# A change to a kernel

A Trainium2 kernel in raw Bass. Each change is traced through the code before it is run; then its result is given, and at the end why.

## The inputs

From the reference program:

~~~python
D_MODEL = 1024
BATCH = 1
SEQ = 512
DEPTH = 1
N_MIXERS = 2
RMS_EPS = 1e-6
DN_HEAD_DIM = 128
DN_HEADS = D_MODEL // DN_HEAD_DIM
DN_WIDTH = DN_HEADS * DN_HEAD_DIM
DN_CONV = 4
DN_CHUNK = 64
DN_IN = 4 * DN_WIDTH + 2 * DN_HEADS
SWA_HEAD_DIM = 64
SWA_HEADS = D_MODEL // SWA_HEAD_DIM
SWA_KV_HEADS = SWA_HEADS // 8
SWA_GROUP = SWA_HEADS // SWA_KV_HEADS
SWA_QKV = (SWA_HEADS + 2 * SWA_KV_HEADS) * SWA_HEAD_DIM
WINDOW = 128
SWA_BLOCK = WINDOW
NUM_BUCKETS = 32
MAX_DISTANCE = 128
D_FF = 4 * D_MODEL
N_DN_LAYERS = (DEPTH + N_MIXERS - 1) // N_MIXERS
N_SWA_LAYERS = DEPTH // N_MIXERS
NSA_HEADS = 8
NSA_KV_GROUPS = 2
NSA_HPG = NSA_HEADS // NSA_KV_GROUPS
NSA_HEAD_DIM = 64
NSA_WIDTH = NSA_HEADS * NSA_HEAD_DIM
NSA_KV_WIDTH = NSA_KV_GROUPS * NSA_HEAD_DIM
CMP_BLOCK = 32
CMP_STRIDE = 16
CMP_HIDDEN = 128
SLC_BLOCK = 64
SLC_TOPK = 16
WINDOW_2 = 512
N_BRANCH = 3
FORCED_SCORE = 1.0e4
MLA_HEADS = 8
MLA_NOPE_DIM = 64
MLA_ROPE_DIM = 32
MLA_V_DIM = 64
Q_BLOCK = 128
def setup_inputs(seed=0):
    out = dict(first_inputs(seed))
    for name, value in second_inputs(seed + 1).items():
        if name != "x":
            out[name + "_2"] = value
    return out
def setup_inputs(seed=0):
    import zlib
    import numpy as np
    out = dict(_drawn_inputs(seed))
    spreads = {}
    factors = {'norm_mix': 2.87,
     'norm_mlp': 3.322,
     'norm_final': 3.005,
     'dn_norm_w': 4.762,
     'ada_b_2': 8.0,
     'norm_g_2': 8.0,
     'cmp_pos_2': 8.0,
     'cmp_k_w1_2': 7.184,
     'cmp_k_w2_2': 6.742,
     'q_norm_g_2': 8.0,
     'w_q_up_2': 3.256,
     'kv_norm_g_2': 8.0,
     'final_norm_g_2': 2.818}
    for name, (base, spread) in spreads.items():
        noise = np.random.default_rng([zlib.crc32(name.encode()), seed]).standard_normal(out[name].shape)
        drawn = base * np.exp(spread * noise) if base else spread * noise
        out[name] = __import__('jax').numpy.asarray(drawn.astype(out[name].dtype))
    for name, factor in factors.items():
        out[name] = (out[name] * factor).astype(out[name].dtype)
    return out
~~~

## The kernel

This version passes the check below. Parts that the changes do not touch are left out, as marked.

~~~python
from contextlib import ExitStack
import numpy as np
import concourse.bass as bass
from concourse import mybir
P = 128
D = 1024
T = 512
KT = D // P
CH = T // P
H = 8
FF = 4 * D
QUARTERS = FF // D
EPS = 1e-6
# ... lines 14 to 20 left out
QH, DK = 8, 64
MN, MR = 64, 32
MD = MN + MR
CMP_BLOCK, CMP_STRIDE, CMP_HID = 32, 16, 128
NC = T // CMP_STRIDE - CMP_BLOCK // CMP_STRIDE + 1
NCP = 32
QW = QH * DK
AT_KC, AT_VC, AT_KS, AT_VS, AT_KW, AT_VW = (QW + P * n for n in range(6))
AT_GATE = QW + 6 * P
AT_Z = AT_GATE + 3 * QH
AT_CQ = AT_Z + QW
# ... lines 32 to 44 stand in the diff
NL = len(LEVELS)
def side_by_side(parts):
    cols, at, blocks = {}, 0, []
    for name, block in parts.items():
        cols[name] = (at, at + block.shape[1])
        at += block.shape[1]
        blocks.append(block)
    return np.ascontiguousarray(np.concatenate(blocks, axis=1).astype(np.float32)), cols
def shape_constants():
# ... lines 54 to 56 left out
    parts["mean"] = np.full((P, P), 1.0 / D)
# ... lines 58 to 63 left out
    parts["eps"] = np.tile(np.array([[EPS, 4 * EPS]]), (P, 1))
    return side_by_side(parts)
def shape_constants_2():
# ... lines 67 to 69 left out
    blk, t = np.arange(NCP)[None, None, :], (np.arange(CH) * P)[None, :, None] + i[:, None, None]
    seen = (blk * CMP_STRIDE + CMP_BLOCK - 1 <= t) & (blk < NC)
    parts["cmp_neg"] = np.where(seen, 0.0, NEG).reshape(P, -1)
    parts["cmp_one"] = (seen * 1.0).reshape(P, -1)
    for name, rows, first, width in (("rot", P, 0, 64), ("rot_m", P, 64, 32)):
# ... lines 75 to 80 left out
    for name, first, width in (("freq", 0, 64), ("freq_m", 64, 32)):
        half = width // 2
        inv = np.float32(10000.0) ** (-np.arange(half, dtype=np.float32) / np.float32(half))
        f = np.array([inv[(p - first) % width % half] if first <= p < (P if first == 0 else 96) else 0.0 for p in range(P)])
        parts[name] = f[:, None]
    return side_by_side(parts)
VEC_ROWS = {"norm_mix": KT, "norm_mlp": KT, "norm_final": KT, "norm_g_2": KT, "final_norm_g_2": KT,
            "ada_b_2": 3 * KT, "q_norm_g_2": 2, "kv_norm_g_2": 1, "dn_norm_w": 1, "c_2": KT}
VEC_AT, NVEC = {}, 0
# ... lines 90 to 92 left out
def build(nc, A, out, const_cols, const2_cols):
# ... lines 94 to 96 left out
    with ctx:
# ... lines 98 to 104 left out
        def sem(name):
            return ctx.enter_context(nc.semaphore(name))
# ... lines 107 to 115 left out
        K = {n: const[:, a:b] for n, (a, b) in const_cols.items()}
# ... lines 117 to 119 left out
        V = {n: vec[:, VEC_AT[n]:VEC_AT[n] + r] for n, r in VEC_ROWS.items()}
# ... lines 121 to 129 left out
        gates = sb("gates", [P, H, 4, CH])
# ... lines 131 to 150 left out
        inv = sb("inv", [P, CH, P])
# ... lines 152 to 172 left out
        K2 = {n: const2[:, a:b] for n, (a, b) in const2_cols.items()}
        q2T_at = place[0]
        q2T = sb("q2T", [P, 4, T])
        kT2_at = place[0]
        kT2 = [sb(f"kT2_{b}", [P, T]) for b in range(2)]
        v2 = [sb(f"v2_{b}", [P, CH, P]) for b in range(2)]
        table = sb("table", [P, 4, T])
        cn = sb("cn", [P, 3, T])
        krT_at = place[0]
        krT = sb("krT", [P, T])
# ... lines 183 to 186 left out
        kcr = sb("kcr", [P, 2, NCP])
        ktmp = sb("ktmp", [P, 3, 2, NCP])
        hid = sb("hid", [P, 2, 2, 2, NCP])
        hid4 = sb("hid4", [P, 2, 4, NCP])
# ... lines 191 to 197 left out
        w2c = sb("w2c", [P, 3, DK])
        small = place[0]
        raw = sb("raw", [P, 3, T])
        rcos = sb("rcos", [P, 2, T])
        rsin = sb("rsin", [P, T])
        csq = sb("csq", [P, 2, T])
# ... lines 204 to 217 left out
        csc = at("csc", [P, 2, T], F32, place[0] - 4 * T * 4)
# ... lines 219 to 221 left out
        prob = sb("prob", [P, 2, T])
        probT = sb("probT", [P, 2, T])
# ... lines 224 to 226 left out
        wv = sb("wv", [P, QH, DK])
# ... lines 228 to 249 left out
        ps = ctx.enter_context(nc.psum_tensor("ps", [P, 8, T], F32))
        U = [ps[:, 0, :], ps[:, 1, :]]
        s = {}
        for name in """const_in x_in vec_in vec_tr vec_col xtr xev out_done
# ... lines 254 to 256 left out
            conv0 conv1 tanh seq_ready ztanh z_ready dz_in g_col dps dexp dmask sqs ss_ps norm_dve norm_act
            kk_ps kn_ps low_ready attn_ready kside lev_ready inv_ps inv_ready q_zero q_ps q_ev r_ps vn_ps vb_ready
            mod_c mod_in mod_done c2_in pos_in cpos_in w2_in wv_in
            act_steps dve_steps pool_steps pe_steps
            z_th z_done xa_done q_staged at_s at_max at_neg at_exp at_t at_tev at_o at_inv at_coef at_done
            p_ps p_ev p_rot p_cos p_sin p_q
            w_ps w_ev mlp_relu mlp_f mlp_hi mlp_lo v_ps v_ev st_ps st_ready o_ps o1_ps o1_ev o_ready o_stat o_act o_scaled o_tr g_f g_hi g_lo res""".split():
            s[name] = sem(name)
        w_in = [sem(f"w_in{r}") for r in range(RING)]
        w1_in = [sem(f"w1_in{b}") for b in range(2)]
        wq_in = [sem(f"wq_in{b}") for b in range(2)]
# ... lines 268 to 282 stand in the diff
                    + [f"cos {n}" for n in ROPE] + [f"mix low {k}" for k in tiles],
            "dve": ["mod", "mod gain 1", "mod gain 2", "var 1", "var 2", "inv 2"]
# ... lines 285 to 295 stand in the diff
        def step_count(who, name):
            return STEPS[who].index(name) + 1
        def lane(who):
            count = [0]
            def done(ins, name):
                assert STEPS[who][count[0]] == name, (who, STEPS[who][count[0]], name)
                count[0] += 1
                ins.then_inc(s[who + "_steps"], 1)
            return done
        def after(eng, who, name):
            eng.wait_ge(s[who + "_steps"], step_count(who, name))
        def bc(col_ap, n):
            return col_ap.unsqueeze(2).broadcast_to([P, col_ap.shape[1], n])
        def bc_mid(block, n):
            return block.unsqueeze(1).broadcast_to([P, n, block.shape[1]])
# ... lines 311 to 321 left out
        SCALE, SCALE_M = DK ** -0.5, MD ** -0.5
        def seen_by(name):
            return K2[name].rearrange("p (q n) -> p q n", n=NCP).unsqueeze(2).broadcast_to([P, CH, 4, NCP])
        def by_head(t):
            return t.rearrange("p (q h n) -> p q h n", q=CH, n=NCP)
# ... lines 327 to 329 left out
        def level_halves(block, lv, odd):
            return block.rearrange("p (b o l) -> p b o l", o=2, l=lv)[:, :, odd, :]
        TURNS = [("q", 0), ("k", 0), ("rot", 0)]
        for i in range(16):
# ... lines 334 to 336 left out
            if i < 12 and i % 4 == 1:
                TURNS.append(("rot", i // 4 + 1))
        def turn_bank(what, i):
            return 2 + TURNS.index((what, i)) % 3
        def score_bank(i):
            return 2 + i % 3
        block = ctx.enter_context(nc.Block())
        @block.sync
        def _(sp):
# ... lines 346 to 360 left out
            def load(n, slot, src, cols=P, ks=KT):
                if not isinstance(n, int) or n >= RING:
                    sp.wait_ge(s["w_lo"], n - RING + 1)
                sp.dma_start(stage[:, slot, 0:ks, 0:cols], src).then_inc(w_in[slot], 16)
# ... lines 365 to 392 left out
            for half in range(2):
                sp.dma_start(cpos[0:CMP_BLOCK, half * DK:(half + 1) * DK], A["cmp_pos_2"][0]).then_inc(s["cpos_in"], 16)
            for n, name in enumerate(("k", "k", "v")):
                sp.dma_start(w2c[:, n], A[f"cmp_{name}_w2_2"][0]).then_inc(s["w2_in"], 16)
            first_col = {"kc": AT_KC, "vc": AT_VC, "gate": AT_GATE, "vs": AT_VS, "vw": AT_VW, "cq0": AT_CQ, "cq1": AT_CQ + P,
                         "ckv": AT_CKV, "kr": AT_KR - MN, "ks": AT_KS, "kw": AT_KW}
            for a, name in enumerate(TWO):
# ... lines 400 to 410 left out
                if a == 4:
                    after(sp, "dve", f"x normed {KT - 1}")
                    for w, name1 in enumerate(("k", "v")):
                        for half in range(2):
                            sp.dma_start(w1[w][half * DK:(half + 1) * DK],
                                         A[f"cmp_{name1}_w1_2"][0].rearrange("(l d) h -> d l h", d=DK)).then_inc(w1_in[w], 16)
# ... lines 417 to 449 left out
        def _(act):
            def split_hi(n, slot, cols=P, halves=0, ks=KT):
# ... lines 452 to 456 left out
                act.activation(whi[:, slot, 0:ks, 0:cols], stage[:, slot, 0:ks, 0:cols], ACT.Copy).then_inc(s["w_hi"], 1)
            def norm_squares(m, k):
                if m * KT + k >= 2:
                    act.wait_ge(s["n_stat"], m * KT + k - 1)
                act.activation(sqn[:, k % 2], xT[:, k], ACT.Square).then_inc(s["n_sq"], 1)
            def norm_rest(m):
                act.wait_ge(s["n_stat"], (m + 1) * KT)
                act.activation(rs[:, :], ps[:, 2, :], ACT.Sqrt, bias=K["eps"][:, 0:1]).then_inc(s["n_sqrt"], 1)
# ... lines 465 to 480 left out
            def tap0(h, seq):
# ... lines 482 to 485 left out
                act.activation(acc[:, :], ps[:, (0, 1, 1)[seq], :], ACT.Copy,
                               scale=convw[:, 9 + seq, bass.ds(h, 1)]).then_inc(s["conv0"], 1)
            def seq_tanh(h, seq):
                act.wait_ge(s["conv1"], (h * 3 + seq) * 3 + 3)
                act.activation(th[:, :], acc[:, :], ACT.Tanh, scale=0.5).then_inc(s["tanh"], 1)
            def squares(h, w, src):
# ... lines 492 to 494 left out
                act.activation(sq[:, w], src[:, :], ACT.Square).then_inc(s["sqs"], 1)
# ... lines 496 to 505 left out
            act.activation(dtb[:, 1, :], dtb[:, 1, :], ACT.Exp).then_inc(s["gate_act"], 1)
            act.wait_ge(s["ba_col"], 1)
            act.activation(gtmp[:, 0], batok[:, :, 0:H], ACT.Tanh, scale=0.5).then_inc(s["gate_act"], 1)
            act.wait_ge(s["gate_dve"], 2)
            act.activation(gtmp[:, 2], gtmp[:, 2], ACT.Exp, scale=-1.0).then_inc(s["gate_act"], 1)
            act.wait_ge(s["gate_act"], 3)
            act.activation(gtmp[:, 2], gtmp[:, 2], ACT.Ln, bias=1.0).then_inc(s["gate_act"], 1)
            act.wait_ge(s["gate_ps"], 1)
            for n in range(3):
                act.activation(gates[:, :, 1 + n, :].rearrange("p h c -> p c h"),
                               ps[:, 4, 32 * n:32 * n + 32].rearrange("p (c h) -> p c h", h=H),
                               ACT.Exp).then_inc(s["gate_ready"], 1)
            act.activation(cact[:, :], V["c_2"], ACT.Tanh, scale=0.5).then_inc(s["mod_c"], 1)
# ... lines 519 to 525 left out
            def norm_roots(h, col):
                act.wait_ge(s["norm_dve"], h * 5 + 2)
                act.activation(col[:, 2:4, :], col[:, 0:2, :], ACT.Sqrt).then_inc(s["norm_act"], 1)
# ... lines 529 to 543 left out
            def head(h, par, last):
# ... lines 545 to 566 left out
                for c in range(CH):
                    act.wait_ge(s["v_ps"], h * 4 + c + 1)
                    act.activation(vnew[:, c, :], ps[:, 3, 0:P], ACT.Copy).then_inc(s["v_ev"], 1)
                    if c:
# ... lines 571 to 573 left out
                        act.activation(o1[:, :], ps[:, 3, P:2 * P], ACT.Copy,
                                       scale=gates[:, bass.ds(h, 1), 1, c]).then_inc(s["o1_ev"], 1)
# ... lines 576 to 590 left out
                act.activation(th[:, :], ps[:, 0, :], ACT.Tanh, scale=0.5).then_inc(s["ztanh"], 1)
# ... lines 592 to 606 left out
            def squares1(m, k):
# ... lines 608 to 610 left out
                act.activation(nsq[:, k % 2], xT[:, k], ACT.Square).then_inc(s["n_sq"], 1)
# ... lines 612 to 615 left out
            act.activation(rs1[:, :], ps[:, 2, :], ACT.Sqrt, bias=K["eps"][:, 0:1]).then_inc(s["n_sqrt"], 1)
# ... lines 617 to 637 left out
            for k in range(KT):
                act.wait_ge(s["res"], QUARTERS * KT + k + 1)
                if k >= 2:
                    after(act, "pe", f"square sums {k - 2}")
                if k == 0:
                    act.wait_ge(s["mlp_f"], QUARTERS * KT)
                act.activation(nsq[:, k % 2], xT[:, k], ACT.Square)
                done(act.activation(relu[:, k % 2], xT[:, k], ACT.Square, scale=V["norm_final"][:, k:k + 1]), f"squares {k}")
            after(act, "dve", "var 2")
            done(act.activation(hf1[:, 1], hf1[:, 0], ACT.Sqrt), "root 2")
            done(act.activation(rs1[:, :], ps[:, 2, :], ACT.Sqrt, bias=K["eps"][:, 0:1]), "root 1")
            for k in range(KT):
                after(act, "dve", f"h {k}")
                done(act.activation(hhi[:, k], relu[:, k % 2], ACT.Identity, bias=mod[:, k:k + 1]), f"h high {k}")
            raw_of = {n: x % 3 for x, n in enumerate(AUX)}
            for a, name in enumerate(TWO):
                act.wait_ge(s["w_used"], U_TWO + a + 1)
                src = ps[:, (U_TWO + a) % 2, :]
                if name in ("kc", "vc"):
                    dst = (kcT, vcT)[a][:, :]
                elif name[0] == "c":
                    dst = cn[:, a - TWO.index("cq0")]
                else:
                    x = AUX.index(name)
                    if x >= 3:
                        after(act, "dve", f"post {AUX[x - 3]}")
                    dst = raw[:, x % 3]
                done(act.activation(dst, src, ACT.Copy), f"ev {name}")
                split_hi(U_TWO + a + RING, (U_TWO + a) % RING)
# ... lines 667 to 697 stand in the diff
                act.wait_ge(s["at_neg"], n + 1)
                if i >= 2:
                    act.wait_ge(s["at_t"], n - 1)
                    act.wait_ge(s["at_inv"], n - 1)
                act.activation(prob[:, i % 2, 0:keys], ps[:, bank, 0:keys], ACT.Exp, scale=exp_scale,
                               bias=aneg[:, i % 2:i % 2 + 1], accum_out=asum[:, i % 2:i % 2 + 1]).then_inc(s["at_exp"], 1)
            def turned(i, n, keys):
# ... lines 705 to 707 left out
                act.activation(probT[:, i % 2, 0:keys], ps[:, 5 + i % 2, 0:keys], ACT.Copy).then_inc(s["at_tev"], 1)
            def attend(first, count, exp_scale, between, bank_of=score_bank):
                for i in range(count + 2):
# ... lines 711 to 713 left out
                    if i >= 2:
                        turned(i - 2, first + i - 2, ((i - 2) % 4 + 1) * P)
            with act.Fori(0, 2) as j:
                act.wait_ge(s["at_done"], j * 32 + 1)
                for par in range(2):
                    act.activation(qh[:, par:par + 1], q2T[:, bass.ds(j * 2 + par, 1), :], ACT.Copy)\
                        .then_inc(s["q_staged"], 1)
                def between(i):
                    if i % 8 == 1 and i > 1:
# ... lines 723 to 726 left out
                        act.activation(zth[:, :], ps[:, u % 2, :], ACT.Tanh, scale=0.5).then_inc(s["z_th"], 1)
                        split_hi(j * 4 + U_Z + RING + u, u, halves=16)
                attend(j * 32, 32, SCALE, between)
            def mix_high(k):
                after(act, "dve", f"mixed {k}")
                done(act.activation(hhi[:, k], gated[:, k % 2], ACT.Copy), f"mix high {k}")
            for k in range(KH):
                mix_high(k)
            after(act, "pe", "latent values")
            done(act.activation(v_mla[:, :, :], ps[:, 0:4, :], ACT.Copy), "latent values")
# ... lines 737 to 767 left out
        def _(pool):
# ... lines 769 to 790 left out
                pool.tensor_tensor(gd[:, :, :], bc_mid(K[("after", "upto")[w]], CH), bc(gcol[:, :], P), ALU.mult)\
# ... lines 792 to 847 left out
            for a, name in enumerate(TWO):
                split_lo(U_TWO + a + RING, (U_TWO + a) % RING)
                if a == 0:
                    after(pool, "dve", f"x normed {KT - 1}")
                    done(pool.memset(xb[:, :, :, :], 0.0), "window zero")
                    pool.memset(kcr[:, :, :], 0.0)
                    done(pool.memset(vbd[:, :, :, :], 0.0), "block zero")
                if name in ROPE:
                    r = ROPE.index(name)
                    after(pool, "act", f"ev {name}")
                    if r == 0:
# ... lines 859 to 866 stand in the diff
                for u in range(4):
                    split_lo(j * 4 + U_Z + RING + u, u)
            def mix_low(k):
                after(pool, "act", f"mix high {k}")
                done(pool.tensor_tensor(hlo[:, k], gated[:, k % 2], hhi[:, k], ALU.subtract), f"mix low {k}")
            for k in range(KH):
                mix_low(k)
            with pool.Fori(0, 2) as j:
                for hh in range(4):
# ... lines 876 to 880 left out
                    if hh:
                        split_lo(j * 4 + U_OUT2 + RING + hh - 1, hh - 1, ks=KH)
                split_lo(j * 4 + U_OUT2 + RING + 3, 3, ks=KH)
            for k in range(KH, KT):
                mix_low(k)
            for m in range(KT - RING):
                split_lo(U_OUT2 + KT + m + RING, m % RING, ks=KH)
        @block.vector
        def _(dve):
# ... lines 890 to 894 left out
            dve.tensor_scalar(V["dn_norm_w"], V["dn_norm_w"], 0.5, None, ALU.mult).then_inc(s["half_ready"], 1)
            def norm(m, gain):
                dve.wait_ge(s["n_sqrt"], m + 1)
                dve.reciprocal(rr[:, :], rs[:, :]).then_inc(s["n_rstd"], 1)
# ... lines 899 to 904 left out
            norm(0, V["norm_mix"])
# ... lines 906 to 911 left out
            def silu2(h, seq, dst):
                dve.wait_ge(s["tanh"], h * 3 + seq + 1)
# ... lines 914 to 940 left out
            def gate(h, n):
                return gates[:, bass.ds(h, 1), n, :].rearrange("p a c -> p (a c)")
            def norms(h, col):
# ... lines 944 to 947 left out
                dve.reciprocal(col[:, 0:2, :], col[:, 0:2, :]).then_inc(s["norm_dve"], 1)
                dve.wait_ge(s["norm_dve"], h * 5 + 2)
                dve.tensor_tensor(col[:, 4, :], gate(h, 0), col[:, 1, :], ALU.mult).then_inc(s["norm_dve"], 1)
                dve.wait_ge(s["norm_dve"], h * 5 + 3)
                dve.tensor_tensor(col[:, 5, :], col[:, 4, :], gate(h, 1), ALU.mult).then_inc(s["norm_dve"], 1)
# ... lines 953 to 979 left out
            def out_scale(h, col):
                dve.wait_ge(s["o_act"], h + 1)
                dve.reciprocal(col[:, 10, :], col[:, 9, :]).then_inc(s["o_stat"], 1)
# ... lines 983 to 1003 left out
            def head(h, par, last):
# ... lines 1005 to 1023 left out
                dve.tensor_tensor(kdec[:, :, :], kn, bc(gate(h, 2), P), ALU.mult).then_inc(s["kside"], 1)
# ... lines 1025 to 1109 left out
            dve.reciprocal(rr1[:, :], rs1[:, :]).then_inc(s["n_rstd"], 1)
# ... lines 1111 to 1172 left out
            for k in range(KT):
                done(dve.scalar_tensor_tensor(out=xT[:, k], in0=xT[:, k], scalar=V["norm_final"][:, k:k + 1],
                                              in1=rr1[:, :], op0=ALU.mult, op1=ALU.mult), f"x normed {k}")
            dve.wait_ge(s["c2_in"], 16)
            dve.tensor_copy(identb[:, :], K["ident"])
            done(dve.tensor_copy(negb[:, :], K2["causal"]), "bf16")
# ... lines 1179 to 1186 left out
            dve.tensor_scalar(ang[:, 0], turn[:, 0], K2["freq"], None, ALU.mult)
            tab(dve.tensor_scalar(ang[:, 1], turn[:, 0], K2["freq_m"], None, ALU.mult))
# ... lines 1189 to 1200 left out
            after(dve, "pe", "positions turned")
            done(dve.tensor_copy(cposT[:, :], ps[:, 7, P:P + CMP_BLOCK]), "positions")
            def window(w, src):
                after(dve, "act", ("ev kc", "ev vc")[w])
                after(dve, "dve", "positions")
                after(dve, "pool", "window zero") if w == 0 else after(dve, "pe", "hidden k")
                for g in range(2):
                    for half in range(2):
                        r, cut = slice(g * DK, (g + 1) * DK), slice(half * CMP_STRIDE, (half + 1) * CMP_STRIDE)
                        ins = dve.tensor_tensor(xb[r, cut, g, 0:NC], windows(src[r, :], half),
                                                cposT[r, cut].unsqueeze(2).broadcast_to([DK, CMP_STRIDE, NC]), ALU.add)
                done(ins, ("window k", "window v")[w])
            def aux_bank(name):
                return ps[:, 2 + AUX.index(name) % 2, :]
            after(dve, "pe", "aux gate")
            done(dve.tensor_copy(gate2[:, :, :], aux_bank("gate")[:, 0:CH * 3 * QH].rearrange("p (c n) -> p c n", c=CH)),
                 "post gate")
            for b, name in enumerate(("vs", "vw")):
                after(dve, "pe", f"aux {name}")
                done(dve.tensor_copy(v2[b][:, :, :], aux_bank(name).rearrange("p (c n) -> p c n", c=CH)), f"post {name}")
# ... lines 1221 to 1232 stand in the diff
                if last:
                    after(dve, "dve", last)
                after(dve, "pe", f"aux {name}")
                after(dve, "act", "tables")
                done(dve.tensor_tensor(rsin[rows_, :], aux_bank(name)[rows_], table[rows_, 2 if name == "kr" else 0], ALU.mult),
                     f"sin {name}")
                after(dve, "dve", f"sin {name}")
                after(dve, "pool", f"cos {name}")
                done(dve.tensor_tensor(dst[rows_], rcos[rows_, r % 2], rsin[rows_, :], ALU.add), f"post {name}")
            def hidden(w):
                after(dve, "act", f"tanh {'kv'[w]}")
# ... lines 1244 to 1266 stand in the diff
            after(dve, "pool", "block zero")
            for g in range(2):
                for h in range(4):
                    r = slice(h * NCP, (h + 1) * NCP)
                    ins = dve.tensor_scalar(vbd[r, g, h], ps[r, 6, 2 * NCP + g * DK:2 * NCP + (g + 1) * DK], 0.5, None,
                                            ALU.mult)
            done(ins, "block values")
            def at_blocks(n):
# ... lines 1275 to 1280 stand in the diff
            after(dve, "dve", "kc sin")
            done(dve.tensor_tensor(kcr[:, :, 0:NC], ktmp[:, 1, :, 0:NC], ktmp[:, 2, :, 0:NC], ALU.add), "kc rotated")
            after(dve, "pe", "block scores")
            for g in range(2):
                for c in range(CH):
                    ins = dve.scalar_tensor_tensor(out=by_head(csc[:, g])[:, c], in0=by_head(ps[:, 4 + g, :])[:, c],
                                                   scalar=SCALE, in1=seen_by("cmp_neg")[:, c], op0=ALU.mult, op1=ALU.add)
            done(ins, "scaled")
            scores = csc[:, :, :].rearrange("p g (r n) -> p (g r) n", n=NCP)
            after(dve, "dve", "scaled")
            done(dve.tensor_reduce(csm[:, 0], scores, AX.X, ALU.max), "max")
            after(dve, "dve", "max")
            done(dve.tensor_tensor(scores, scores, bc(csm[:, 0], NCP), ALU.subtract), "less max")
            after(dve, "act", "block exp")
            done(dve.tensor_reduce(csm[:, 1], scores, AX.X, ALU.add), "sum")
            after(dve, "dve", "sum")
            for g in range(2):
                ins = dve.tensor_tensor(by_head(csc[:, g]), by_head(csc[:, g]), seen_by("cmp_one"), ALU.mult)
            done(ins, "seen")
            done(dve.reciprocal(csm[:, 2], csm[:, 1]), "sum inv")
            after(dve, "dve", "sum inv")
            after(dve, "dve", "gates")
            done(dve.tensor_tensor(csm[:, 3].rearrange("p (g q h) -> p g q h", g=2, q=CH),
                                   csm[:, 2].rearrange("p (g q h) -> p g q h", g=2, q=CH),
                                   gate2[:, :, :].rearrange("p q (g h b) -> p g q h b", g=2, b=3)[:, :, :, :, 0], ALU.mult),
# ... lines 1306 to 1311 stand in the diff
                dve.wait_ge(s["at_s"], n + 1)
                if i >= 2:
                    dve.wait_ge(s["at_exp"], n - 1)
                c = slice(i % 2, i % 2 + 1)
                dve.tensor_reduce(amax[:, c], ps[:, bank, 0:keys], AX.X, ALU.max).then_inc(s["at_max"], 1)
                dve.wait_ge(s["at_max"], n + 1)
                dve.tensor_scalar(aneg[:, c], amax[:, c], -exp_scale, None, ALU.mult).then_inc(s["at_neg"], 1)
            def attend(first, count, exp_scale, weigh, combine, between, bank_of=score_bank):
                for i in range(count + 3):
# ... lines 1321 to 1323 left out
                    if 1 <= i <= count:
                        k, n = i - 1, first + i - 1
                        dve.wait_ge(s["at_exp"], n + 1)
                        dve.reciprocal(ainv[:, k % 4:k % 4 + 1], asum[:, k % 2:k % 2 + 1]).then_inc(s["at_inv"], 1)
# ... lines 1328 to 1335 left out
            with dve.Fori(0, 2) as j:
# ... lines 1337 to 1343 left out
                def weigh(k):
                    pair, g, b, c = k // 16, k // 8 % 2, k // 4 % 2, slice(k % 4, k % 4 + 1)
# ... lines 1346 to 1348 left out
                def combine(k, n):
                    dve.wait_ge(s["at_coef"], n + 1)
                    o = o_nsa[:, k % 4, bass.ds(j * 2 * DK + (k // 16 * DK + k // 8 % 2 * 256), DK)]
                    dve.scalar_tensor_tensor(out=o, in0=ps[:, 7, 0:DK], scalar=acoef[:, k % 4:k % 4 + 1], in1=o,
                                             op0=ALU.mult, op1=ALU.add).then_inc(s["at_done"], 1)
                attend(j * 32, 32, SCALE, weigh, combine, between)
            def mix(k):
                after(dve, "pe", f"turned {k}")
# ... lines 1357 to 1365 left out
            with dve.Fori(0, 2) as j:
                def rotate(hh):
# ... lines 1368 to 1370 left out
                    dve.tensor_tensor(qsin[0:MD, :], ps[0:MD, turn_bank("rot", hh), :], table[0:MD, 2], ALU.mult)\
# ... lines 1372 to 1405 left out
        def _(pe):
# ... lines 1407 to 1628 left out
            for k in range(KT):
                after(pe, "act", f"squares {k}")
                pe.matmul(ps[:, 2, :], K["mean"], nsq[:, k % 2], start=(k == 0), stop=(k == KT - 1))
                done(pe.matmul(ps[:, 3, :], K["mean"], relu[:, k % 2], start=(k == 0), stop=(k == KT - 1)),
                     f"square sums {k}")
            def aux(name):
                x = AUX.index(name)
                after(pe, "act", f"ev {name}")
                if x >= 2:
                    after(pe, "dve", f"post {AUX[x - 2]}")
                if x == 4:
                    after(pe, "dve", "var 2")
                bank, src = ps[:, 2 + x % 2, :], raw[:, x % 3]
                if name == "gate":
                    after(pe, "dve", "var 1")
                    for c in range(CH):
                        mm = pe.transpose(bank[:, c * 3 * QH:(c + 1) * 3 * QH], src[0:3 * QH, c * P:(c + 1) * P],
                                          ident[0:3 * QH, 0:3 * QH])
                elif name[0] == "v":
                    if name == "vs":
                        after(pe, "dve", "var 2")
                    for c in range(CH):
                        mm = pe.transpose(bank[:, c * P:(c + 1) * P], src[:, c * P:(c + 1) * P], ident)
                elif name == "kr":
                    mm = pe.matmul(bank[0:MD], K2["rot_m"][MN:MD, 0:MD], src[MN:MD], start=True, stop=True)
                else:
                    mm = pe.matmul(bank, K2["rot"], src, start=True, stop=True)
                done(mm, f"aux {name}")
            def hidden(w):
                pe.wait_ge(w1_in[w], 32)
                after(pe, "dve", ("window k", "window v")[w])
                for l in range(CMP_BLOCK):
                    mm = pe.matmul(ps[:, 4 + w, 0:2 * NCP], w1[w][:, l], xb[:, l].rearrange("p g n -> p (g n)"),
                                   start=(l == 0), stop=(l == CMP_BLOCK - 1))
                done(mm, ("hidden k", "hidden v")[w])
            pe.wait_ge(s["c2_in"], 16)
            for a, name in enumerate(TWO):
                if a >= 2:
                    after(pe, "act", f"ev {TWO[a - 2]}")
                n = U_TWO + a
                unit(n, n % RING, hhi, hlo, ready=(lambda k: after(pe, "dve", f"norm low {k}")) if a == 0 else None)
                if a == 1:
                    pe.wait_ge(s["cpos_in"], 32)
                    after(pe, "dve", "mod")
                    done(pe.transpose(ps[:, 7, P:P + CMP_BLOCK], cpos[0:CMP_BLOCK, :], ident[0:CMP_BLOCK, 0:CMP_BLOCK]),
# ... lines 1674 to 1718 stand in the diff
                                   vbd[:, g].rearrange("p h d -> p (h d)"), start=True, stop=True)
            done(mm, "block values")
            def attend(first, count, q_of, k_of, v_of, stream, bank_of=score_bank, bank_free=None, between=lambda i: None):
                def fill(n):
                    for _ in range(n):
                        next(stream, None)
                for i in range(count + 3):
# ... lines 1726 to 1736 left out
                    if 2 <= i < count + 2:
# ... lines 1738 to 1741 left out
                        for c in range(qt + 1):
                            mm = pe.transpose(ps[:, 5 + k % 2, c * P:(c + 1) * P], prob[:, k % 2, c * P:(c + 1) * P], ident)
                        mm.then_inc(s["at_t"], 1)
                        fill(1)
                    if i >= 3:
                        k, n, qt = i - 3, first + i - 3, (i - 3) % 4
                        pe.wait_ge(s["at_tev"], n + 1)
                        pe.wait_ge(s["at_done"], n + 1)
                        for c in range(qt + 1):
                            mm = pe.matmul(ps[:, 7, 0:DK], probT[:, k % 2, c * P:(c + 1) * P], v_of(k, c),
                                           start=(c == 0), stop=(c == qt))
                        mm.then_inc(s["at_o"], 1)
# ... lines 1754 to 1760 stand in the diff
                        if u >= 2:
                            pe.wait_ge(s["z_done"], j * 4 + u - 1)
                        yield from unit_parts(j * 4 + U_Z + u, u, hhi, hlo)
                pe.wait_ge(s["q_staged"], j * 2 + 2)
                attend(j * 32, 32, lambda i: qh[group(i), i // 16, i % 4 * P:(i % 4 + 1) * P],
                       lambda i: kT2[i // 4 % 2][group(i), 0:(i % 4 + 1) * P],
                       lambda i, c: v2[i // 4 % 2][:, c, group(i)], z_units())
                pe.wait_ge(s["z_done"], j * 4 + 4)
            pe.wait_ge(s["at_done"], 65)
            def turn_mixed(k):
                if k >= 4:
                    after(pe, "dve", f"mixed {k - 4}")
# ... lines 1773 to 1775 left out
                done(mm, f"turned {k}")
            for k in range(KH):
                turn_mixed(k)
            for k in range(2):
                after(pe, "dve", f"mixed {k}")
            pe.wait_ge(s["wv_in"], 16)
            for c in range(CH):
                mm = pe.matmul(ps[:, c, :], cn[:, 2, c * P:(c + 1) * P], wv[:, :, :].rearrange("p h d -> p (h d)"),
                               start=True, stop=True)
            done(mm, "latent values")
            after(pe, "act", "latent values")
            after(pe, "dve", "rotated keys")
            with pe.Fori(0, 2) as j:
                def out_units():
                    for u in range(4):
                        if u >= 2:
                            pe.wait_ge(s["xa_done"], j * 4 + u - 1)
                        yield from unit_parts(j * 4 + U_OUT2 + u, u, hhi, hlo, ks=range(KH),
                                              ready=(lambda k: after(pe, "pool", f"mix low {k}")) if u == 0 else None)
                def bank_free(what, i):
                    t = TURNS.index((what, i)) - 3
                    if t >= 0:
# ... lines 1798 to 1800 left out
                        else:
                            pe.wait_ge(s["p_sin" if kind == "rot" else "p_ev"], j * 4 + e + 1)
# ... lines 1803 to 1883 left out
~~~

## The check

Each version is built for the chip and then run in the instruction-level simulator with its race detector on. The run must end, and the outputs must be finite and agree with the reference within bounds. A version can fail by a data race, a semaphore race, a deadlock, NaN or inf, wrong values, a read of memory that it has not written, or a refusal by the build. The simulator fills memory that was never written with NaN and refuses most reads of bytes that still belong to an earlier tile. The race detector takes semaphore waits and drains, with what follows from them, as order. Queue order serves between TensorE's matmuls and transposes, except in the row-tile case below; on another engine it does not order a compute instruction's write after an earlier compute instruction's read, whatever the distance. It also counts as data races, when nothing orders them, two engines on one PSUM bank and 32-partition quadrant, reads included; two matmuls from different row tiles of one tiling mode into one bank and quadrant; and two Pool instructions in which different Q7 cores both read or both write the same 16 partitions, the cores being counted from each operand's start partition. A wait on an engine's compute instruction covers its earlier compute instructions. Most reads of SBUF or PSUM bytes last written under another tensor's name are refused, padding included.

## Change 1, to the kernel above

~~~diff
--- before.py
+++ after.py
@@ -32,13 +32,13 @@
 AT_CKV = AT_CQ + 256
 AT_KR = AT_CKV + P
 AT_ZM = AT_KR + MR
-TWO = ["kc", "vc", "gate", "vs", "vw", "cq0", "cq1", "ckv", "kr", "ks", "kw", "q0", "q1", "q2", "q3"]
+TWO = ["kc", "vc", "gate", "vs", "vw", "q0", "q1", "q2", "q3", "ks", "kw", "cq0", "cq1", "ckv", "kr"]
 U_Z = U_TWO + len(TWO)
 U_OUT2 = U_Z + KT
 KH = KT // 2
 UNITS = U_OUT2 + 2 * KT
-AUX = ["gate", "vs", "vw", "kr", "ks", "kw", "q0", "q1", "q2", "q3"]
-ROPE = ["kr", "ks", "kw", "q0", "q1", "q2", "q3"]
+AUX = ["gate", "vs", "vw", "q0", "q1", "q2", "q3", "ks", "kw", "kr"]
+ROPE = ["q0", "q1", "q2", "q3", "ks", "kw", "kr"]
 TWO_PI = 6.28125, 0.0019350051879882812, 3.0199159819567e-07
 MAGIC = 1.5 * 2.0 ** 23
 LEVELS = [1, 2, 4, 8, 16, 32, 64]
@@ -268,15 +268,16 @@
         tiles = range(KT)
         STEPS = {
             "pe": ["modulation"] + [f"square sums {k}" for k in tiles] + ["positions turned"]
-                  + ["aux gate", "aux vs", "aux vw", "sum cq", "hidden k", "aux kr", "sum ckv", "aux ks", "aux kw", "aux q0",
-                     "hidden v", "aux q1", "aux q2", "aux q3", "second layer", "rotate kc", "block scores", "block turned",
-                     "block values"] + [f"turned {k}" for k in range(KH)] + ["latent values"]
+                  + ["aux gate", "aux vs", "aux vw", "aux q0", "hidden k", "aux q1", "aux q2", "hidden v", "aux q3",
+                     "aux ks", "second layer", "aux kw", "rotate kc", "block scores", "sum cq", "aux kr", "sum ckv",
+                     "block turned", "block values"] + [f"turned {k}" for k in range(KH)] + ["latent values"]
                   + [f"turned {k}" for k in range(KH, KT)]
                   + [f"out sums {k}" for k in tiles] + [f"back {k}" for k in tiles],
             "act": [f"squares {k}" for k in tiles] + ["root 2", "root 1"] + [f"h high {k}" for k in tiles]
-                   + ["ev kc", "ev vc", "ev gate", "ev vs", "ev vw", "gate tanh", "ev cq0", "tables", "ev cq1", "square cq0",
-                      "square cq1", "ev ckv", "ev kr", "square ckv", "ev ks", "root cq", "ev kw", "root ckv", "tanh k",
-                      "ev q0", "ev q1", "ev q2", "tanh v", "ev q3", "block exp", "block turned"] + [f"mix high {k}" for k in range(KH)] + ["latent values"]
+                   + ["ev kc", "ev vc", "ev gate", "ev vs", "ev vw", "gate tanh", "ev q0", "tables", "ev q1", "ev q2",
+                      "tanh k", "ev q3", "ev ks", "tanh v", "ev kw", "ev cq0", "ev cq1", "square cq0", "square cq1",
+                      "ev ckv", "block exp", "ev kr", "root cq", "square ckv", "root ckv", "block turned"]
+                   + [f"mix high {k}" for k in range(KH)] + ["latent values"]
                    + [f"mix high {k}" for k in range(KH, KT)] + [f"out squares {k}" for k in tiles] + ["out root"]
                    + [f"out rows {k}" for k in tiles],
             "pool": ["window zero", "block zero"]
@@ -285,11 +286,11 @@
                    + ["h 0"] + [f"{what} {k - d}" for k in range(1, KT) for what, d in (("h", 0), ("norm low", 1))]
                    + [f"norm low {KT - 1}", "inv 1"] + [f"x normed {k}" for k in tiles]
                    + ["bf16"] + [f"table {n}" for n in range(9)] + ["positions", "post gate", "post vs", "post vw", "window k",
-                      "gates", "inv cq", "cq 0", "cq 1", "sin kr", "post kr", "window v", "inv ckv", "ckv",
-                      "sin ks", "post ks", "sin kw", "post kw", "hidden k", "sin q0", "post q0", "sin q1", "post q1",
-                      "sin q2", "post q2", "hidden v", "hidden v 4", "sin q3", "post q3", "kc", "block values",
-                      "kc cos", "kc sin", "kc rotated", "scaled", "max", "less max", "sum",
-                      "seen", "sum inv", "coef", "probs", "block out"] + [f"mixed {k}" for k in range(KH)] + ["rotated keys"]
+                      "gates", "sin q0", "post q0", "window v", "sin q1", "post q1", "hidden k", "sin q2", "post q2",
+                      "sin q3", "post q3", "hidden v", "hidden v 4", "sin ks", "post ks", "kc", "block values", "kc cos",
+                      "sin kw", "post kw", "kc sin", "kc rotated", "scaled", "max", "less max", "sum", "seen", "sum inv",
+                      "coef", "probs", "sin kr", "post kr", "inv cq", "cq 0", "cq 1", "inv ckv", "ckv", "block out"]
+                   + [f"mixed {k}" for k in range(KH)] + ["rotated keys"]
                    + [f"mixed {k}" for k in range(KH, KT)] + [f"x {k}" for k in tiles] + ["out inv"] + [f"y {k}" for k in tiles],
         }
         assert all(len(set(v)) == len(v) for v in STEPS.values())
@@ -667,31 +668,27 @@
                 if name == "vw":
                     after(act, "dve", "post gate")
                     done(act.activation(gate2[:, :, :], gate2[:, :, :], ACT.Tanh, scale=0.5), "gate tanh")
-                if name == "cq0":
+                if name == "q0":
                     after(act, "dve", "table 8")
                     done(act.activation(table[:, :, :], table[:, :, :], ACT.Sin), "tables")
+                if name in ("q2", "ks"):
+                    w = ("q2", "ks").index(name)
+                    after(act, "pe", f"hidden {'kv'[w]}")
+                    done(act.activation(hid[:, w, 0], ps[:, 4 + w, 0:2 * NCP].rearrange("p (g n) -> p g n", g=2),
+                                        ACT.Tanh, scale=0.5), f"tanh {'kv'[w]}")
                 if name == "cq1":
                     after(act, "act", "ev cq1")
                     for w in range(2):
                         done(act.activation(csq[:, w], cn[:, w], ACT.Square), f"square cq{w}")
-                if name == "kr":
-                    after(act, "pe", "sum cq")
-                    after(act, "act", "ev ckv")
-                    done(act.activation(csq[:, 0], cn[:, 2], ACT.Square), "square ckv")
-                if name == "ks":
-                    done(act.activation(rcos[:, 0], ps[:, 6, :], ACT.Sqrt, scale=4.0, bias=K["eps"][:, 0:1]), "root cq")
-                if name == "kw":
-                    after(act, "pe", "sum ckv")
-                    done(act.activation(csq[:, 1], ps[:, 7, :], ACT.Sqrt, scale=8.0, bias=K["eps"][:, 0:1]), "root ckv")
-                    after(act, "pe", "hidden k")
-                    done(act.activation(hid[:, 0, 0], ps[:, 4, 0:2 * NCP].rearrange("p (g n) -> p g n", g=2),
-                                        ACT.Tanh, scale=0.5), "tanh k")
-                if name == "q2":
-                    after(act, "pe", "hidden v")
-                    done(act.activation(hid[:, 1, 0], ps[:, 5, 0:2 * NCP].rearrange("p (g n) -> p g n", g=2),
-                                        ACT.Tanh, scale=0.5), "tanh v")
-            after(act, "dve", "less max")
-            done(act.activation(csc[:, :, :], csc[:, :, :], ACT.Exp), "block exp")
+                if name == "ckv":
+                    after(act, "dve", "less max")
+                    done(act.activation(csc[:, :, :], csc[:, :, :], ACT.Exp), "block exp")
+            after(act, "pe", "sum cq")
+            done(act.activation(prob[:, 0], ps[:, 6, :], ACT.Sqrt, scale=4.0, bias=K["eps"][:, 0:1]), "root cq")
+            after(act, "act", "ev ckv")
+            done(act.activation(csq[:, 0], cn[:, 2], ACT.Square), "square ckv")
+            after(act, "pe", "sum ckv")
+            done(act.activation(probT[:, 0], ps[:, 7, :], ACT.Sqrt, scale=8.0, bias=K["eps"][:, 0:1]), "root ckv")
             after(act, "pe", "block turned")
             done(act.activation(cpT[:, :, :], ps[:, 6:8, :], ACT.Copy), "block turned")
             def soft(i, n, exp_scale, keys, bank):
@@ -859,8 +856,6 @@
                         after(pool, "act", "tables")
                     if r >= 2:
                         after(pool, "dve", f"post {ROPE[r - 2]}")
-                    if r == 0:
-                        after(pool, "dve", "cq 1")
                     done(pool.tensor_tensor(rcos[:, r % 2], raw[:, AUX.index(name) % 3],
                                             table[:, 3 if name == "kr" else 1], ALU.mult), f"cos {name}")
             with pool.Fori(0, 2) as j:
@@ -1221,12 +1216,6 @@
             window(0, kcT)
             after(dve, "act", "gate tanh")
             done(dve.tensor_scalar(gate2[:, :, :], gate2[:, :, :], 0.5, 0.5, ALU.mult, ALU.add), "gates")
-            after(dve, "act", "root cq")
-            done(dve.reciprocal(rcos[:, 1], rcos[:, 0]), "inv cq")
-            after(dve, "dve", "inv cq")
-            for w in range(2):
-                done(dve.scalar_tensor_tensor(out=cn[:, w], in0=cn[:, w], scalar=V["q_norm_g_2"][:, w:w + 1], in1=rcos[:, 1],
-                                              op0=ALU.mult, op1=ALU.mult), f"cq {w}")
             def rotated(name, dst, last):
                 r = ROPE.index(name)
                 rows_ = slice(MN, MD) if name == "kr" else slice(0, P)
@@ -1244,23 +1233,16 @@
                 done(dve.scalar_tensor_tensor(out=hid[:, w, 1], in0=hid[:, w, 0], scalar=1.0,
                                               in1=ps[:, 4 + w, 0:2 * NCP].rearrange("p (g n) -> p g n", g=2),
                                               op0=ALU.add, op1=ALU.mult), f"hidden {'kv'[w]}")
-            rotated("kr", krT[:, :], None)
+            rotated("q0", q2T[:, 0], None)
             window(1, vcT)
-            after(dve, "act", "root ckv")
-            done(dve.reciprocal(csq[:, 0], csq[:, 1]), "inv ckv")
-            after(dve, "dve", "inv ckv")
-            done(dve.scalar_tensor_tensor(out=cn[:, 2], in0=cn[:, 2], scalar=V["kv_norm_g_2"], in1=csq[:, 0],
-                                          op0=ALU.mult, op1=ALU.mult), "ckv")
-            rotated("ks", kT2[0][:, :], "post kr")
-            rotated("kw", kT2[1][:, :], "post ks")
+            rotated("q1", q2T[:, 1], "post q0")
             hidden(0)
-            rotated("q0", q2T[:, 0], "post kw")
-            rotated("q1", q2T[:, 1], "post q0")
             rotated("q2", q2T[:, 2], "post q1")
+            rotated("q3", q2T[:, 3], "post q2")
             hidden(1)
             after(dve, "dve", "hidden v")
             done(dve.tensor_copy(hid4[:, :, :, :], hid[:, 1, 1].unsqueeze(2).broadcast_to([P, 2, 4, NCP])), "hidden v 4")
-            rotated("q3", q2T[:, 3], "post q2")
+            rotated("ks", kT2[0][:, :], "post q3")
             after(dve, "pe", "second layer")
             done(dve.tensor_scalar(ktmp[:, 0], ps[:, 6, 0:2 * NCP].rearrange("p (g n) -> p g n", g=2), 0.5, None, ALU.mult),
                  "kc")
@@ -1275,6 +1257,7 @@
                 return table[:, n, CMP_BLOCK - 1::CMP_STRIDE].unsqueeze(1).broadcast_to([P, 2, NC])
             after(dve, "dve", "kc")
             done(dve.tensor_tensor(ktmp[:, 1, :, 0:NC], ktmp[:, 0, :, 0:NC], at_blocks(1), ALU.mult), "kc cos")
+            rotated("kw", kT2[1][:, :], "post ks")
             after(dve, "pe", "rotate kc")
             done(dve.tensor_tensor(ktmp[:, 2, :, 0:NC], ps[:, 7, 0:2 * NCP].rearrange("p (g n) -> p g n", g=2)[:, :, 0:NC],
                                    at_blocks(0), ALU.mult), "kc sin")
@@ -1306,6 +1289,18 @@
                  "coef")
             after(dve, "dve", "coef")
             done(dve.tensor_tensor(scores, scores, bc(csm[:, 3], NCP), ALU.mult), "probs")
+            rotated("kr", krT[:, :], "post kw")
+            after(dve, "act", "root cq")
+            done(dve.reciprocal(prob[:, 1], prob[:, 0]), "inv cq")
+            after(dve, "dve", "inv cq")
+            for w in range(2):
+                done(dve.scalar_tensor_tensor(out=cn[:, w], in0=cn[:, w], scalar=V["q_norm_g_2"][:, w:w + 1], in1=prob[:, 1],
+                                              op0=ALU.mult, op1=ALU.mult), f"cq {w}")
+            after(dve, "act", "root ckv")
+            done(dve.reciprocal(probT[:, 1], probT[:, 0]), "inv ckv")
+            after(dve, "dve", "inv ckv")
+            done(dve.scalar_tensor_tensor(out=cn[:, 2], in0=cn[:, 2], scalar=V["kv_norm_g_2"], in1=probT[:, 1],
+                                          op0=ALU.mult, op1=ALU.mult), "ckv")
             after(dve, "pe", "block values")
             done(dve.tensor_copy(o_nsa[:, :, :], ps[:, 2:6, :]), "block out")
             def most(i, n, exp_scale, keys, bank):
@@ -1674,45 +1669,48 @@
                          "positions turned")
                 if TWO[a - 1] in AUX and a:
                     aux(TWO[a - 1])
-                if name == "kr":
+                if name == "q1":
+                    hidden(0)
+                if name == "q3":
+                    hidden(1)
+                if name == "kw":
+                    pe.wait_ge(s["w2_in"], 48)
+                    after(pe, "dve", "hidden v 4")
+                    pe.matmul(ps[:, 6, 0:2 * NCP], w2c[:, 0:2].rearrange("p a c -> p (a c)"),
+                              hid[:, 0, 1].rearrange("p g n -> p (g n)"), start=True, stop=True)
+                    for g in range(2):
+                        mm = pe.matmul(ps[:, 6, 2 * NCP + g * DK:2 * NCP + (g + 1) * DK],
+                                       hid4[:, g].rearrange("p r n -> p (r n)"), w2c[:, 2], start=True, stop=True)
+                    done(mm, "second layer")
+                if name == "cq0":
+                    after(pe, "dve", "kc")
+                    after(pe, "dve", "positions")
+                    done(pe.matmul(ps[:, 7, 0:2 * NCP], K2["rot"], ktmp[:, 0].rearrange("p g n -> p (g n)"),
+                                   start=True, stop=True), "rotate kc")
+                if name == "cq1":
+                    after(pe, "dve", "kc rotated")
+                    for h in range(QH):
+                        g, r = h // 4, slice(h // 4 * DK, (h // 4 + 1) * DK)
+                        for c in range(CH):
+                            mm = pe.matmul(ps[:, 4 + g, c * P + h % 4 * NCP:c * P + (h % 4 + 1) * NCP],
+                                           q2T[r, h % 4, c * P:(c + 1) * P], kcr[r, g], start=True, stop=True)
+                    done(mm, "block scores")
+                if name == "ckv":
                     for w in range(2):
                         after(pe, "act", f"square cq{w}")
                         mm = pe.matmul(ps[:, 6, :], K["mean"], csq[:, w], start=(w == 0), stop=(w == 1))
                     done(mm, "sum cq")
-                    hidden(0)
-                if name == "ks":
-                    after(pe, "act", "square ckv")
-                    after(pe, "dve", "positions")
-                    done(pe.matmul(ps[:, 7, :], K["mean"], csq[:, 0], start=True, stop=True), "sum ckv")
-                if name == "q1":
-                    hidden(1)
-            aux("q3")
-            pe.wait_ge(s["w2_in"], 48)
-            after(pe, "act", "root cq")
-            after(pe, "dve", "hidden v 4")
-            pe.matmul(ps[:, 6, 0:2 * NCP], w2c[:, 0:2].rearrange("p a c -> p (a c)"),
-                      hid[:, 0, 1].rearrange("p g n -> p (g n)"), start=True, stop=True)
-            for g in range(2):
-                mm = pe.matmul(ps[:, 6, 2 * NCP + g * DK:2 * NCP + (g + 1) * DK],
-                               hid4[:, g].rearrange("p r n -> p (r n)"), w2c[:, 2], start=True, stop=True)
-            done(mm, "second layer")
-            after(pe, "dve", "kc")
+            aux("kr")
+            after(pe, "act", "square ckv")
+            done(pe.matmul(ps[:, 7, :], K["mean"], csq[:, 0], start=True, stop=True), "sum ckv")
             after(pe, "act", "root ckv")
-            done(pe.matmul(ps[:, 7, 0:2 * NCP], K2["rot"], ktmp[:, 0].rearrange("p g n -> p (g n)"), start=True, stop=True),
-                 "rotate kc")
-            after(pe, "dve", "kc rotated")
-            for h in range(QH):
-                g, r = h // 4, slice(h // 4 * DK, (h // 4 + 1) * DK)
-                for c in range(CH):
-                    mm = pe.matmul(ps[:, 4 + g, c * P + h % 4 * NCP:c * P + (h % 4 + 1) * NCP],
-                                   q2T[r, h % 4, c * P:(c + 1) * P], kcr[r, g], start=True, stop=True)
-            done(mm, "block scores")
             after(pe, "dve", "probs")
             for g in range(2):
                 for c in range(CH):
                     mm = pe.transpose(ps[:, 6 + g, c * P:(c + 1) * P], csc[:, g, c * P:(c + 1) * P], ident)
             done(mm, "block turned")
             after(pe, "act", "block turned")
+            after(pe, "dve", "post kr")
             for g in range(2):
                 for c in range(CH):
                     mm = pe.matmul(ps[:, 2 + c, g * 256:(g + 1) * 256], cpT[:, g, c * P:(c + 1) * P],
@@ -1754,7 +1752,7 @@
             def group(i):
                 return slice(i // 8 % 2 * DK, (i // 8 % 2 + 1) * DK)
             after(pe, "dve", "block out")
-            after(pe, "act", "ev q3")
+            after(pe, "act", "ev kr")
             with pe.Fori(0, 2) as j:
                 def z_units():
                     for u in range(4):
~~~

### Trace

1. The diff in order.
 - `TWO`, `AUX`, `ROPE` move q0..q3 ahead of ks and kw, and cq0, cq1, ckv, kr to the end.
 - `STEPS` lists are reordered to match.
 - ACT: tables follow `ev q0`; tanh k/v follow `ev q2` and `ev ks`; `block exp` follows `ev ckv`; the roots go to `prob[:,0]` and `probT[:,0]`.
 - Pool: the `cq 1` wait goes.
 - DVE: the rotations are reordered; the latent norms move after `probs` and use `prob[:,1]` and `probT[:,1]`.
 - PE: second layer, `rotate kc`, `block scores` and `sum cq` enter the loop (banks 4 to 7); `post kr` is awaited before block values, and `ev kr` replaces `ev q3`.

2. Does PE emit its list? `unit` a=3,4,5 brings aux gate, vs, vw. a=6: aux q0, hidden k. a=7: aux q1. a=8: aux q2, hidden v. a=9: aux q3. a=10: aux ks, second layer. a=11: aux kw, rotate kc. a=12: block scores, since cq0 is not in `AUX`. a=13: sum cq. a=14: nothing. Then aux kr, sum ckv, block turned, block values. That is the new list, so the `lane` assertion holds.

3. ACT emits ev kc, vc, gate, vs, vw, gate tanh, ev q0, tables, ev q1, ev q2, tanh k, ev q3, ev ks, tanh v, ev kw, ev cq0, ev cq1, two squares, ev ckv, block exp, ev kr, root cq, square ckv, root ckv, block turned. This agrees item by item. DVE emits q0, window v, q1, hidden k, q2, q3, hidden v, hidden v 4, ks, kc, block values, kc cos, kw, kc sin, kc rotated, softmax to probs, kr, cq, ckv, block out. It agrees too. Pool's cosine list is built from `ROPE`.

4. Is there a cycle early in the loop? DVE `post q0` needs aux q0, tables and cos q0; all come from ev q0. Window v needs hidden k, which PE issues at a=6 after window k. ACT's tanh k needs that same hidden k; ev q2 before it needs unit a=7 and `post vw`. PE's unit a=8 needs ev q1, aux q2 needs ev q2 and post q0, and hidden v needs window v. DVE hidden k needs tanh k, already free of any later PE step. No edge points back.

5. Middle: PE at a=10 waits for `hidden v 4`. DVE reaches it through post q3 (aux q3, a=9) and tanh v (after ev ks; hidden v at a=8). Ev ks needs unit a=9 and post q1. Closed. PE at a=11 waits for `kc`; DVE is past post ks, whose aux ks was issued before the second layer. At a=12 PE waits for `kc rotated`, which needs post kw (aux kw, a=11) and rotate kc (a=11). Cos kw needs ev kw and post q3. Closed.

6. End: ACT blocks on `less max` before ev kr. DVE gets there from block scores at a=12, while `unit kr` needs ev cq1, already issued. DVE `sum` needs block exp, then sin kr needs aux kr, which needs ev kr and post ks. ACT root cq needs sum cq (a=13). Sum ckv needs square ckv; block turned needs probs and root ckv, and neither depends on it. Block values need post kr. DVE's inv ckv needs root ckv. The chain ends at block out. Pool does its low splits before the cosine of the same trip, so with the four-slot ring unit a=14 needs the split of trip 10, ahead of cos kw.

7. Raw slots: ev with x waits for post of x-3. Q0 (x=3) takes slot 0 after post gate, q3 (x=6) slot 0 after post q0, kr (x=9) slot 0 after post q3. Each post waited for its PE and Pool readers. `rcos`: kr has r=6, slot 0, and Pool waits for post ks (r=4). `rsin` is guarded by the `last` arguments q0 to q1 to q2 to q3 to ks to kw to kr. With the roots out of `rcos`, the deleted `cq 1` wait guards nothing.

8. Banks 2 and 3: aux q0 goes to 3 after post vs, q1 to 2 after post vw, kw (x=8) to 2 after post q3, kr (x=9) to 3 after post ks. Block values write 2 to 5; `post kr` covers the bank 3 reader, and covers on DVE the earlier `scaled` reads of 4 and 5. Block scores overwrite 4 and 5 after kc rotated, past hidden k and v on DVE, which themselves waited for the tanh reads.

9. Bank 6: does sum cq clobber the second layer's result? DVE reads bank 6 in `kc` and `block values`; both precede kc rotated, awaited at a=12. Bank 7: rotate kc waits for `positions`; its reader kc sin precedes kc rotated too. Sum ckv is therefore ordered. Block turned writes 6 and 7 after root ckv, which follows root cq. The start flags clear bits for a whole bank, as the Trainium skill's PSUM page says, but no partial sum is open there.

10. Scratch: `prob[:,0]` is written by ACT, read by DVE after root cq; `prob[:,1]` is written by inv cq and awaited before both products. The same holds for `probT`. Attention's first Exp into `prob` waits for `at_neg`, a DVE increment after ckv and block out. Transposes read only the keys just written. These are SBUF operands, legal for both engines.

11. `csq[:,0]`: square ckv rewrites it after ACT has waited for sum cq, the reader. `cn` is rewritten by DVE only after the roots, whose sums followed the squares. Block scores read `q2T` and `kcr`; post q3 and kc rotated are both covered.

12. Does `csc` overlap something now live longer? It sits at `place[0] - 4 * T * 4`; the layout at 204 to 217 is left out. An overlap with `rsin` would expose sin kr against block turned, but no printed line establishes it. Likewise the place of `prob` relative to `raw` follows unprinted lines; it is allocated with `sb`, as fresh storage is.

13. U banks 0 and 1: `ev kr` is now the last evacuation and is awaited before z_units. It also covers ev ckv in the other bank. SP's choice of q columns at 400 to 410 is left out.

14. The printed orders, waits and banks all close. The riskiest new access is block values into bank 3 beside the kr rotation, closed by `after(pe, "dve", "post kr")`. The remaining doubt is aliasing of `csc` and `prob`. The forecast is a pass.

Verdict before the run: it passes the check (chance of passing: 79 in 100).

### Result

The version passed the check.

## Why change 1 passed

A near version failed with a data race:

~~~text
RaceCondition: Single-core race (core 0)
READ(cn_117) without proper synchronization with prior op WRITE(cn_117) which is Activation instruction #506, but this READ is only synchronized with Activation instructions through #505.
Prior Instruction I-1747 : ACT Activation wait:S[w_used]>=119 out=[dt.float32@cn_117_set+1024:[[1536, 128], [1, 512]]] in=[dt.float32@ps_set:[[4096, 128], [1, 512]], 0, 1, 0] func=ActivationFunctionType.Copy  update:S[act_steps]++1
Current Instruction I-1761 : ACT Activation out=[dt.float32@csq_139_set:[[1024, 128], [1, 512]]] in=[dt.float32@cn_117_set+1024:[[1536, 128], [1, 512]], 0, 1, 0] func=ActivationFunctionType.Square  update:S[act_steps]++1
~~~

From that version to this one:

~~~diff
--- before.py
+++ after.py
@@ -686,4 +686,5 @@
             after(act, "pe", "sum cq")
             done(act.activation(prob[:, 0], ps[:, 6, :], ACT.Sqrt, scale=4.0, bias=K["eps"][:, 0:1]), "root cq")
+            after(act, "act", "ev ckv")
             done(act.activation(csq[:, 0], cn[:, 2], ACT.Square), "square ckv")
             after(act, "pe", "sum ckv")
~~~

The easiest place to break was a read after write on ScalarE. `ev ckv` writes `cn[:, 2]`, and `square ckv` reads it into `csq[:, 0]`. The change moves the square out of the loop, behind `block exp`, `ev kr` and `root cq`. The wait moves with it: `after(act, "act", "ev ckv")`.

No other wait covers that write. `sum cq` waits for `square cq0` and `square cq1`, which precede `ev ckv`. `less max` rests on `block scores`, issued at a=12, before unit ckv. Of the evacuations, the unit at a=14 waits only for `ev cq1`, and `aux kr`, which waits for `ev kr`, comes after `sum cq`.

The near version differs only by this line. Its message names I-1747, a Copy into `cn_117_set+1024` (offset 2 x 512, so `cn[:, 2]`), and I-1761, the Square reading it: synchronized through #505, while the write is #506. That matches the analysis above. The kernel before the change had the same wait in its `name == "kr"` branch.

The deciding rule, from the message, is that queue order on ScalarE does not order a read after an earlier write. The Trainium skill's VectorE page measures stale same-engine reads for adjacent VectorE instructions and for a ScalarE accumulator output used as the next instruction's `scale` operand. This pair, with other instructions between, is not run on a chip.

The trace in hindsight. One detail of step 1 is false: `sum cq` does not enter the PE loop, since it already stood there under `name == "kr"` and only moves to `name == "ckv"`. Nothing later rests on that. The pass rests on steps 2 to 11, whose orders, slots and banks recount correctly. What is missing is the proven edge: step 11 treats the overwrite of `csq[:,0]` and says "`cn` is rewritten by DVE only after the roots", but never asks what orders the ScalarE read of `cn[:, 2]` after `ev ckv`, and step 1 does not list that moved wait. Step 14 names block values into bank 3 as riskiest instead. Step 6 takes the ring as four slots, step 12 takes `prob` as fresh storage because it is allocated with `sb`, and steps 12 and 13 rest on left-out lines. The pass settles, for the simulator, the doubts over `csc`, `prob` and the q columns.

To carry over. When a ScalarE read moves away from the ScalarE instruction that writes its input, check that a wait that covers that write, or an explicit drain, moves with it, or that waits on other engines in between really depend on that write.
